# A change to a kernel

A Trainium2 kernel in raw Bass. Each change is traced through the code before it is run; then its result is given, and at the end why.

## The inputs

From the reference program:

~~~python
D_MODEL = 2048
BATCH = 1
SEQ = 512
DEPTH = 2
DEC_BATCH = 8
DEC_SEQ = 4
PAST_LEN = 1024
PAGE_SIZE = 128
N_A_LAYERS = DEPTH // 2
N_B_LAYERS = DEPTH - N_A_LAYERS
D_RNN = (D_MODEL * 5) // 4
LRU_BLOCK = 256
N_LRU_BLOCKS = D_RNN // LRU_BLOCK
CONV_W = 4
LRU_C = 8.0
HEAD_DIM = 128
N_HEADS = D_MODEL // HEAD_DIM
KV_HEADS = 4
GROUP = N_HEADS // KV_HEADS
ATT_WIDTH = N_HEADS * HEAD_DIM
KV_WIDTH = KV_HEADS * HEAD_DIM
Q_BLOCK = 128
LOGIT_BIAS_INIT = -8.0
EPS = 1e-6
kernel_name = "yoco_rglru_stickbreaking_step"
~~~

The reference program's inputs, by name, type and shape:

~~~text
x_prompt: float32 [1, 512, 2048]
x_sample: float32 [8, 4, 2048]
cache_k: float32 [80, 128, 4, 128]
cache_v: float32 [80, 128, 4, 128]
state_conv: float32 [8, 1, 3, 2560]
state_h: float32 [8, 1, 2560]
page_table: int32 [8, 8]
g_pre: float32 [2, 2048]
g_post: float32 [2, 2048]
a_w_in: float32 [1, 2048, 5120]
a_conv_w: float32 [1, 4, 2560]
a_conv_b: float32 [1, 2560]
a_w_r: float32 [1, 10, 256, 256]
a_b_r: float32 [1, 2560]
a_w_i: float32 [1, 10, 256, 256]
a_b_i: float32 [1, 2560]
a_lambda: float32 [1, 2560]
a_w_out: float32 [1, 2560, 2048]
kv_norm: float32 [2048]
w_k: float32 [2048, 512]
w_v: float32 [2048, 512]
b_w_in: float32 [1, 2048, 4096]
b_logit: float32 [1, 16]
b_w_out: float32 [1, 2048, 2048]
~~~

## The kernel

This version passes the check below. Parts that the changes do not touch are left out, as marked.

~~~python
from contextlib import ExitStack
import concourse.bass as bass
from concourse import mybir
F32 = mybir.dt.float32
F32R = mybir.dt.float32r
I32 = mybir.dt.int32
ALU = mybir.AluOpType
ACT = mybir.ActivationFunctionType
P = 128
D = 2048
KD = D // P
SEQ = 512
NB, NT = 8, 4
NS = NB * NT
TOK = SEQ + NS
HALF = TOK // 2
RNN = 2560
KR = RNN // P
BLK = 256
NBLK = RNN // BLK
CW = 4
SW = CW - 1
LRU_C = 8.0
DH = 128
NH, NKV, GRP = 16, 4, 4
KVW = NKV * DH
PAGE = 128
NPAGE = 8
EPS = 1e-6
SCALE = DH ** -0.5
UT = 8
ROW_CW, ROW_CB, ROW_BR, ROW_BI, ROW_LAM, ROW_SC, ROW_SH = 0, 4, 5, 6, 7, 8, 8 + NB * SW
CROWS = ROW_SH + NB
ST_CP, ST_HP, ST_CS, ST_HS = 0, SW, SW + 1, SW + 1 + NB * SW
SCOLS = ST_HS + NB
# ... lines 36 to 51 left out
        self.eng, self.sem, self.origin, self.local = eng, sem, 0, 0
    def done(self, ins):
        ins.then_inc(self.sem, 1)
        self.local += 1
        self.eng.wait_ge(self.sem, self.origin + self.local)
    def loop(self, i, first, per):
        self.start, self.per = self.origin + self.local, per
        self.origin, self.local = (i - first) * per + self.start, 0
    def leave(self, rounds):
        assert self.local == self.per, self.local
        self.origin, self.local = self.start + rounds * self.per, 0
def build(nc, a, out):
    ctx = ExitStack()
    with ctx:
        def sem(name):
            return ctx.enter_context(nc.semaphore(name))
        base = (nc.sbuf_base + 31) // 32 * 32 if isinstance(nc.sbuf_base, int) else 0
        at = [base]
        def sb(name, shape, dt=F32, offset=None):
            size = 4
            for n in shape[1:]:
                size *= n
            if offset is None:
                offset = at[0]
                at[0] += (size + 31) // 32 * 32
            return nc.alloc_sbuf_tensor_at(name, list(shape), dt, offset=offset), offset
        U, U_AT = sb("U", [P, 40, TOK], F32R)
        Y, Y_AT = sb("Y", [P, KR, TOK])
        raw, _ = sb("raw", [P, 2, UT, P])
        WS, _ = sb("WS", [P, 2, 2, UT, P], F32R)
        GW, GW_AT = sb("GW", [P, 2, 2, BLK])
        GWS, GWS_AT = sb("GWS", [P, 2, 2, 2, BLK], F32R)
        T, T_AT = sb("T", [P, 12, 572])
        RS, _ = sb("RS", [P, TOK])
        CH, _ = sb("CH", [P, KR, CROWS])
        C8, _ = sb("C8", [P, 2, KR])
        SM, _ = sb("SM", [P, 8, KR])
        GN, _ = sb("GN", [P, KD, 5])
        SO, _ = sb("SO", [P, KR, SCOLS])
        IDN, _ = sb("IDN", [P, P])
        ONE, _ = sb("ONE", [P, P])
        TRI, _ = sb("TRI", [P, 2, P], F32R)
        MSK, _ = sb("MSK", [P, 2 * P])
        BIAS, _ = sb("BIAS", [P, NH])
        QS, _ = sb("QS", [P, NH * NS])
        KST, _ = sb("KST", [P, NKV, NS])
        VST, _ = sb("VST", [P, KVW])
        PT, _ = sb("PT", [1, NB * NPAGE], I32)
        KVP, _ = sb("KVP", [P, 4, SEQ], F32R, offset=GWS_AT)
        KPG, _ = sb("KPG", [P, 2, NB, KVW], offset=U_AT)
        VPG, _ = sb("VPG", [P, 2, NB, KVW], offset=U_AT + 2 * NB * KVW * 4)
# ... lines 103 to 111 stand in the diff
        xT = nc.dram_tensor("scratch_x", (KD, P, TOK), F32, kind="Internal").ap()
        x1T = nc.dram_tensor("scratch_x1", (KD, P, TOK), F32, kind="Internal").ap()
        masks = sem("masks")
# ... lines 115 to 172 left out
        d_exp = sem("d_exp")
        d_at = sem("d_at")
        d_pv_b = sem("d_pv_b")
# ... lines 176 to 183 stand in the diff
        unit_done = sem("unit_done")
        strip_out = sem("strip_out")
        ident = sem("ident")
        ones = sem("ones")
        rows_t = sem("rows_t")
        rows_c = sem("rows_c")
        lam_abs = sem("lam_abs")
        x_t = sem("x_t")
        x_out = sem("x_out")
        x_high = sem("x_high")
        x_low = sem("x_low")
        x_sq = sem("x_sq")
        sq_sum = sem("sq_sum")
        x_kept = [sem(f"x_kept{n}") for n in range(4)]
        ms_done = sem("ms_done")
        ms_out = sem("ms_out")
        ms_root = sem("ms_root")
        gw_in = sem("gw_in")
        gw_high = sem("gw_high")
        gw_low = sem("gw_low")
# ... lines 204 to 217 left out
        dve_step = sem("dve_step")
# ... lines 219 to 228 left out
        def d_weights(rows):
            return T[0:rows, 4, 0:SEQ].rearrange("p (b k x) -> p k b x", k=NKV, b=NB)
        def d_bank(b):
# ... lines 232 to 239 stand in the diff
        w_i = a["a_w_i"].rearrange("l g (t p) n -> (l g) p t n", p=P)
        def y_slot(kt, part):
# ... lines 242 to 283 stand in the diff
            with sp.Fori(1, NBLK) as i:
                load_block(i, False)
            def load_pair_b(i):
                for s in range(2):
                    t0 = 0
                    for u, tiles in enumerate(B_TILES):
# ... lines 290 to 295 left out
            def reload(src, kept, o):
                if kept:
                    sp.wait_ge(x1_kept, 16 * KD)
                else:
                    sp.wait_ge(x_kept[o % 4], 16 * (o // 4 + 1))
# ... lines 301 to 369 left out
            for n in range(4):
                sp.wait_ge(yt_out, 4 * n + 4)
                sp.wait_ge(yt_out_s, 4 * n + 4)
                cols = slice(n * SEQ, (n + 1) * SEQ)
# ... lines 374 to 379 left out
        def _(pool):
# ... lines 381 to 384 left out
            pool.memset(ONE[:], 1.0).then_inc(ones, 1)
# ... lines 386 to 396 left out
            def fold(of, m, slot, gain):
                pool.wait_ge(unit_in[slot], of * 8 + 16 * (m // 2 + 1))
                g = GN[:, slot * UT:(slot + 1) * UT, gain:gain + 1].to_broadcast([P, UT, P])
                pool.tensor_tensor(raw[:, slot], raw[:, slot], g, ALU.mult).then_inc(w_fold, 1)
            def add_square(n, par, norm_no, first):
                pool.wait_ge(x_sq, n + 1)
                sq = T[:, 4 + par, 0:TOK]
                if first:
                    if norm_no:
                        pool.wait_ge(ms_done, norm_no)
                    ins = pool.tensor_copy(T[:, 6, 0:TOK], sq)
                else:
                    pool.wait_ge(sq_sum, n)
# ... lines 410 to 426 stand in the diff
                                               (T[:, 10, 0:SEQ], VST[0:NS, bass.ds(k * DH, DH)], v_stored, v_p, v_s))[which]
                pool.dma_start(to[0].rearrange("(t p) k d -> p t k d", p=P)[:, :, bass.ds(k, 1), :]
                               .rearrange("p t o d -> p t (o d)"), tile.rearrange("p (t d) -> p t d", t=4)).then_inc(sem_, 16)
                pool.dma_start(to_s.rearrange("b t k d -> (b t) k d")[:, bass.ds(k, 1), :]
# ... lines 431 to 457 left out
            pool.wait_ge(q_low, NH)
            pool.memset(OA[:], 0.0)
            for b in (6, 7):
# ... lines 461 to 470 stand in the diff
                pe.matmul(psum, w_hi, x_hi, start=first, stop=False)
                pe.matmul(psum, w_hi, x_lo, start=False, stop=False)
                return pe.matmul(psum, w_lo, x_hi, start=False, stop=last)
            def unit(m, slot, s, tiles, hi_of, lo_of, first, last, wait_tile=None, halfway=None):
                pe.wait_ge(w_low, m + 1)
                for c, kt in enumerate(tiles):
                    if halfway is not None and c == 2:
                        halfway()
                    if wait_tile is not None:
                        wait_tile(kt)
                    for h in range(2):
                        cols = slice(h * HALF, (h + 1) * HALF)
                        ins = three_pass(PS[:, s % 2, h, 0:HALF], WS[:, slot, 0, c, :], WS[:, slot, 1, c, :],
                                         U[:, hi_of(kt), cols], U[:, lo_of(kt), cols],
                                         first and c == 0, last and c == len(tiles) - 1)
                ins.then_inc(unit_done, 1)
            def x_hi(kt):
                return kt
# ... lines 489 to 529 stand in the diff
                    pe.wait_ge(ms_out, 1)
                for o in range(2):
                    for g in range(2):
# ... lines 533 to 535 left out
                        for k in range(2):
                            for h in range(2):
                                cols = slice(h * HALF, (h + 1) * HALF)
# ... lines 539 to 545 left out
            def pair_b(i, first):
                for s in range(2):
                    pe.wait_ge(strip_out, i * 2 + (SB0 + s - 1))
                    t0 = 0
                    for u, tiles in enumerate(B_TILES):
                        def wait_tile(kt):
                            pe.wait_ge(y_low, kt + 1)
# ... lines 553 to 560 left out
            for n in range(5):
                if n >= 2:
                    pe.wait_ge(st_out, n - 1)
# ... lines 564 to 570 stand in the diff
                a_ = k * 16 + (4 * g + s)
                q0, j = FIRST_Q[s], 3 - s
                if s == 0:
# ... lines 574 to 579 left out
                three_pass(zs[:, s % 2, q0:SEQ], KVP[:, 0, j * P:(j + 1) * P], KVP[:, 1, j * P:(j + 1) * P],
                           U[:, 32 + 2 * (g % 2), q0:SEQ], U[:, 33 + 2 * (g % 2), q0:SEQ], True, True).then_inc(qk_done, 1)
# ... lines 582 to 609 left out
            def turn_kv(k, which):
# ... lines 611 to 620 left out
                pe.transpose(zs[0:NS, 1, 0:P], T[:, 6 + which, SEQ:TOK], IDN[:]).then_inc(kv_t, 1)
            def pair(k, off, att=None, tail=None, turn=False, units=True, first=False):
                for s in range(4):
# ... lines 624 to 633 left out
                    if units:
                        if s % 2 == 0:
                            pe.wait_ge(strip_out, k * 10 + (SD0 + off // 2 + s // 2 - 1))
                        def wait_tile(kt):
                            pe.wait_ge(x1_low, kt + 1)
                        unit(k * 20 + (D0 + off + s), s % 2, s // 2, range(s % 2 * UT, (s % 2 + 1) * UT), x_hi, x_lo,
# ... lines 640 to 646 stand in the diff
                        pv(*tail, 3)
                    if turn and s < 2:
                        turn_kv(k, s)
# ... lines 650 to 702 left out
            def d_step(n, slot, pages, before=None, first=False):
# ... lines 704 to 710 left out
                for b in range(NB):
# ... lines 712 to 714 left out
                    for k in range(NKV):
                        cols = slice(k * P + b * 16, k * P + b * 16 + 16)
# ... lines 717 to 738 left out
            def pair_e(i, first):
                for s in range(4):
                    if s % 2 == 0:
                        pe.wait_ge(strip_out, i * 2 + (SE0 + s // 2 - 1))
                    def wait_tile(kt):
                        pe.wait_ge(y2_low, kt + 1)
                    unit(i * 4 + (E0 + s), s % 2, s // 2, range(s % 2 * UT, (s % 2 + 1) * UT), x_hi, x_lo,
                         s % 2 == 0, s % 2 == 1, wait_tile if first and s < 2 else None)
# ... lines 747 to 753 stand in the diff
                pe.wait_ge(y_sum, o + 1)
                if o >= 2:
                    pe.wait_ge(yt_out, o - 1)
                    pe.wait_ge(yt_out_s, o - 1)
                for t in range(4):
                    pe.transpose(Z[:, o % 2, 0, t * P:(t + 1) * P], Y[:, o, t * P:(t + 1) * P], IDN[:])
# ... lines 760 to 768 stand in the diff
                    act.wait_ge(unit_in[slot], n * 16 + 16)
                nc.scalar.activation(WS[:, slot, 0, 0:tiles, :], raw[:, slot, 0:tiles, :], ACT.Copy).then_inc(w_high, 1)
# ... lines 771 to 792 stand in the diff
                    act.wait_ge(y_done, i * 2)
                for j in range(2):
                    nc.scalar.activation(T[:, 8 + j, 0:TOK], T[:, 4 + j, 0:TOK], ACT.Tanh,
                                         scale=C8[:, 1, bass.ds(i * 2 + j, 1)]).then_inc(decay, 1)
                for j in range(2):
                    nc.scalar.activation(T[:, 4 + j, 0:TOK], T[:, 4 + j, 0:TOK], ACT.Exp,
                                         scale=C8[:, 0, bass.ds(i * 2 + j, 1)]).then_inc(decay, 1)
            def chain_root(i):
                for j in range(2):
                    act.wait_ge(q_ready, i * 2 + (j + 1))
                    nc.scalar.activation(T[:, 10 + j, 0:TOK], T[:, 10 + j, 0:TOK], ACT.Sqrt).then_inc(q_root, 1)
            def sigmoid_gate(i, j):
                act.wait_ge(strip_out, i * 4 + (3 + j))
                nc.scalar.activation(T[:, j, SW:SW + TOK], Y[:, bass.ds(i * 2 + j, 1), :].rearrange("p o n -> p (o n)"),
# ... lines 807 to 813 stand in the diff
                    if s == 1:
                        act.wait_ge(gw_in, i * 32 + 32)
                        if not first:
                            act.wait_ge(gates_done, i * 4)
                        nc.scalar.activation(GWS[:, 0], GW[:], ACT.Copy).then_inc(gw_high, 1)
                    if s == 2 and not first:
                        chain_root(i - 1)
                    if s in (3, 5):
                        j = (s - 3) // 2
                        act.wait_ge(xc_ready, i * 2 + (j + 1))
                        nc.scalar.activation(U[:, 32 + 2 * j, :], T[:, 2 + j, 0:TOK], ACT.Copy).then_inc(xc_high, 1)
# ... lines 825 to 829 left out
                for o in range(2):
                    for g in range(2):
                        act.wait_ge(gates_done, i * 4 + (2 * o + g + 1))
                        nc.scalar.activation(
                            T[:, 4 + 2 * g + o, 0:TOK].rearrange("p (a n) -> p a n", a=2), Z[:, g, :, 0:HALF],
                            ACT.Sigmoid, bias=CH[:, bass.ds(i * 2 + o, 1), ROW_BR + g].rearrange("p o -> p o")).then_inc(gates_out, 1)
# ... lines 836 to 838 left out
            def y_split(kt):
                act.wait_ge(y_done, kt + 1)
                if kt == 2:
                    act.wait_ge(unit_done, A_UNITS)
                nc.scalar.activation(U[:, y_slot(kt, 0), :], Y[:, kt, :], ACT.Copy).then_inc(y_high, 1)
            chain_decay(NBLK - 1)
            for kt in range(8):
                y_split(kt)
            high(B0 + 1, 1, (B0 + 1) // 2)
            chain_root(NBLK - 1)
# ... lines 849 to 855 stand in the diff
                    if not (first and n == 0):
                        high(i * 6 + (B0 + n + 1), (n + 1) % 2, i * 3 + (B0 + n + 1) // 2, B_TILES[(n + 1) % 3],
# ... lines 858 to 866 stand in the diff
            pair_b(KD // 2 - 1, False, True)
            root(1)
            high(D0 + 1, 1, (D0 + 1) // 2, folded=True)
# ... lines 870 to 876 stand in the diff
                a_ = k * 16 + (4 * g + s)
                q = slice(FIRST_Q[s], SEQ)
                act.wait_ge(z_out, a_ + 1)
                if not (isinstance(a_, int) and a_ == 0):
                    act.wait_ge(sp_ready, a_)
                steps.done(nc.scalar.activation(T[:, 1, q], T[:, 0, q], ACT.Abs))
                steps.done(nc.scalar.activation(T[:, 1, q], T[:, 1, q], ACT.Exp, scale=-1.0))
                nc.scalar.activation(T[:, 1, q], T[:, 1, q], ACT.Ln, bias=1.0).then_inc(l_ready, 1)
            def exp_arg(k, g, s):
# ... lines 886 to 890 left out
                nc.scalar.activation(T[:, 4, q], T[:, 3, q], ACT.Exp).then_inc(at_exp, 1)
            def at_split(k, g, s):
# ... lines 893 to 897 left out
                nc.scalar.activation(U[:, 38, q], T[:, 4, q], ACT.Copy).then_inc(at_high, 1)
# ... lines 899 to 914 left out
            def pair(k, off, g=None, att=None, tail=None, gate=None, turn=False, units=True, first=False, last=False):
                for s in range(4):
# ... lines 917 to 929 left out
                    before = (*att, s - 1) if att and s else (*tail, 3) if tail and s == 0 else None
# ... lines 931 to 977 left out
            def d_exps(n, rows):
# ... lines 979 to 990 left out
                nc.scalar.activation(KVP[:, 0, :], T[:, 2, q], ACT.Copy).then_inc(d_high, 1)
# ... lines 992 to 994 left out
                nc.scalar.activation(d_weights(rows), d_columns(T[0:rows, 3, q]), ACT.Exp).then_inc(d_exp, 1)
            d_exps(0, NS)
            with act.Fori(1, NPAGE + 1) as n:
                steps.loop(n, 1, 2)
                for b in range(0, NB, 2):
# ... lines 1000 to 1002 left out
                    nc.scalar.activation(KPT[:, b % 4, :], d_bank(b), ACT.Copy).then_inc(kp_even, 1)
# ... lines 1004 to 1006 left out
            for o in range(KD):
                nc.scalar.activation(U[:, o, :], Y[:, o, :], ACT.Copy).then_inc(y2_high, 1)
            def pair_e(i, first, last):
                for s in range(4):
                    if not (first and s == 0) and not (last and s == 3):
# ... lines 1012 to 1020 stand in the diff
            pair_e(KD // 2 - 1, False, True)
            root(3)
            for o in range(KD):
                act.wait_ge(yt_done, o + 1)
                nc.scalar.activation(YO[:, 0:4, o * P:(o + 1) * P], Z[:, o % 2, 0, :].rearrange("p (t n) -> p t n", t=4),
                                     ACT.Copy).then_inc(yt_out, 1)
        @block.vector
        def _(dve):
            steps = Steps(dve, dve_step)
            V = nc.vector
            def low(m, slot, tiles=UT):
# ... lines 1032 to 1066 stand in the diff
            steps.done(V.reciprocal(s2, s_))
            steps.done(V.tensor_tensor(s_, s2, e, ALU.mult))
            steps.done(V.tensor_tensor(s2, s_, s_, ALU.mult))
            steps.done(V.tensor_scalar(q, s2, 1.0 / 19, None, ALU.mult))
            for n in (17, 15, 13, 11, 9, 7, 5, 3):
                steps.done(V.scalar_tensor_tensor(q, q, 1.0 / n, s2, ALU.add, ALU.mult))
# ... lines 1073 to 1077 left out
            def norm(k):
                ms, y, t = T[:, 7, 0:TOK], T[:, 8, 0:TOK], T[:, 9, 0:TOK]
                dve.wait_ge(ms_done, k + 1)
                V.tensor_scalar(halves(ms), Z[:, 0, :, 0:HALF], 1.0 / D, EPS, ALU.mult, ALU.add).then_inc(ms_out, 1)
                dve.wait_ge(ms_root, k + 1)
                steps.done(V.reciprocal(RS[:], y))
                steps.done(V.tensor_tensor(t, RS[:], RS[:], ALU.mult))
# ... lines 1085 to 1095 stand in the diff
                return CH[:, bass.ds(i * 2 + j, 1), row]
# ... lines 1097 to 1103 stand in the diff
                V.tensor_copy(smp[:, :, 0:SW], CH[:, bass.ds(i * 2 + j, 1), ROW_SC:ROW_SH]
                              .rearrange("p o (b w) -> p (o b) w", w=SW))
                ins = V.tensor_tensor(smp[:, :, SW:SW + NT],
                                      ps[:, 1, SEQ - HALF:HALF].rearrange("p (b t) -> p b t", t=NT),
                                      RS[:, SEQ:TOK].rearrange("p (b t) -> p b t", t=NT), ALU.mult)
                ins.then_inc(strip_out, 1)
                dve.wait_ge(strip_out, i * 4 + (j + 1))
# ... lines 1111 to 1123 left out
            def out_gate(i, j):
                dve.wait_ge(unit_done, i * 8 + (4 + 2 * (j + 1)))
                V.tensor_tensor(halves(y_tile(i, j)), PS[:, j % 2, :, 0:HALF], halves(RS[:]), ALU.mult).then_inc(strip_out, 1)
# ... lines 1127 to 1133 left out
            def one_minus_a2(i):
                dve.wait_ge(decay, i * 4 + 4)
                for j in range(2):
# ... lines 1137 to 1139 left out
                    V.scalar_tensor_tensor(q, q, 1.0, T[:, 8 + j, 0:TOK], ALU.add, ALU.mult).then_inc(q_ready, 1)
            def recur(i, j):
# ... lines 1142 to 1149 left out
                steps.done(V.tensor_tensor(b0, b0, SM[:, 5, 0:NB], ALU.add))
                steps.done(V.tensor_tensor_scan(h, av, b, 0.0, ALU.mult, ALU.add))
                st = SO[:, bass.ds(i * 2 + j, 1), :].rearrange("p o c -> p (o c)")
                V.tensor_copy(st[:, ST_HP:ST_HP + 1], h[:, SEQ - 1:SEQ])
                V.tensor_copy(st[:, ST_HS:SCOLS], h[:, SEQ:TOK].rearrange("p (b t) -> p b t", t=NT)[:, :, NT - 1])
# ... lines 1155 to 1161 stand in the diff
                        gated_input(i - 1)
                    if s == 1:
                        dve.wait_ge(gw_high, i + 1)
                        V.tensor_tensor(GWS[:, 1], GW[:], GWS[:, 0].bitcast(F32), ALU.subtract).then_inc(gw_low, 1)
# ... lines 1166 to 1171 left out
                    if s == 5:
                        for j in range(2):
                            dve.wait_ge(xc_high, i * 2 + (j + 1))
                            V.tensor_tensor(U[:, 33 + 2 * j, :], T[:, 2 + j, 0:TOK], U[:, 32 + 2 * j, :].bitcast(F32),
                                            ALU.subtract).then_inc(xc_low, 1)
# ... lines 1177 to 1276 left out
            def pair(k, off, g=None, att=None, tail=None, gate=None, turn=False, units=True, first=False):
                for s in range(4):
                    before = (*att, s - 1) if att and s else (*tail, 3) if tail and s == 0 else None
# ... lines 1280 to 1450 left out
    arrays, ins = {}, {}
# ... lines 1452 to 1454 left out
        ins[name] = nc.dram_tensor(f"in_{name}_dram", x.shape, _mybir.dt.from_np(x.dtype), kind="ExternalInput").ap()
# ... lines 1456 to 1460 left out
~~~

## The check

Each version is built for the chip and then run in the instruction-level simulator with its race detector on. The run must end, and the outputs must be finite and agree with the reference within bounds. A version can fail by a data race, a semaphore race, a deadlock, NaN or inf, wrong values, a read of memory that it has not written, or a refusal by the build. The simulator fills memory that was never written with NaN and refuses most reads of bytes that still belong to an earlier tile.

## Change 1, to the kernel above

~~~diff
--- before.py
+++ after.py
@@ -103,9 +103,12 @@
         KPT, _ = sb("KPT", [P, 4, KVW], offset=U_AT + 4 * NB * KVW * 4)
         OA, _ = sb("OA", [NKV * GRP * NT, 6, KVW], offset=U_AT + (4 * NB + 4) * KVW * 4)
         YO, _ = sb("YO", [P, 5, D], offset=U_AT)
+        WSX, _ = sb("WSX", [P, 2, 2, UT, P], F32R, offset=U_AT + 32 * TOK * 4)
+        SSQ, _ = sb("SSQ", [P, 4, 5])
+        RT, _ = sb("RT", [P, 5, 5])
         xin, _ = sb("xin", [P, 5, D], offset=Y_AT)
         prow, _ = sb("prow", [CROWS, RNN], offset=GW_AT)
-        grow, _ = sb("grow", [5, D], offset=U_AT + 32 * TOK * 4)
+        grow, _ = sb("grow", [5, D], offset=U_AT + 20 * TOK * 4)
         srow, _ = sb("srow", [SCOLS, RNN], offset=GW_AT)
         PS = ctx.enter_context(nc.psum_tensor("PS", [P, 2, 2, 512], F32))
         Z = ctx.enter_context(nc.psum_tensor("Z", [P, 2, 2, 512], F32))
@@ -176,8 +179,13 @@
         d_sum_b = sem("d_sum_b")
         d_turned = sem("d_turned")
         d_out = sem("d_out")
-        x_in = [sem(f"x_in{t}") for t in range(5)]
+        x_in = [sem(f"x_in{c}") for c in range(4)]
+        x_in_s = sem("x_in_s")
+        gains_in = sem("gains_in")
         rows_in = sem("rows_in")
+        ssq_clear = sem("ssq_clear")
+        ssq_done = sem("ssq_done")
+        diag_ready = sem("diag_ready")
         unit_in = [sem("unit_in0"), sem("unit_in1")]
         w_high = sem("w_high")
         w_low = sem("w_low")
@@ -232,8 +240,8 @@
             return PS[:, b % 4 // 2, b % 2, :]
         def halves(ap):
             return ap.rearrange("p (a n) -> p a n", a=2)
-        def strip_psum(s):
-            return PS[:, s % 2, :, 0:HALF]
+        def z_flat(f):
+            return Z[:, f % 2].rearrange("p a n -> p (a n)")[:, 0:TOK]
         w_in_a = a["a_w_in"].rearrange("l (t p) n -> p (l t) n", p=P)
         w_out_a = a["a_w_out"].rearrange("l (t p) n -> p (l t) n", p=P)
         w_r = a["a_w_r"].rearrange("l g (t p) n -> (l g) p t n", p=P)
@@ -242,42 +250,46 @@
             n = 2 * kt + part
             return 36 + n if n < 4 else n - 4
         FIRST_Q = (2 * P, 2 * P, P, 0)
+        FIRST_SPLITS = (0, 2, 8, 9)
         def y_one(ap):
             return ap.rearrange("p o n -> p (o n)")
         @block.sync
         def _(sp):
-            for t in range(4):
-                sp.dma_start(xin[:, t, :], a["x_prompt"][0, t * P:(t + 1) * P, :]).then_inc(x_in[t], 16)
-            sp.dma_start(xin[0:NS, 4, :], a["x_sample"].rearrange("b t d -> (b t) d")).then_inc(x_in[4], 16)
-            sp.dma_start(grow[0:2, :], a["g_pre"]).then_inc(rows_in, 16)
-            sp.dma_start(grow[2:4, :], a["g_post"]).then_inc(rows_in, 16)
-            sp.dma_start(grow[4:5, :], a["kv_norm"].rearrange("(o n) -> o n", o=1)).then_inc(rows_in, 16)
-            sp.dma_start(prow[0:4, :], a["a_conv_w"][0]).then_inc(rows_in, 16)
-            for row, name in ((ROW_CB, "a_conv_b"), (ROW_BR, "a_b_r"), (ROW_BI, "a_b_i"), (ROW_LAM, "a_lambda")):
-                sp.dma_start(prow[row:row + 1, :], a[name]).then_inc(rows_in, 16)
-            sp.dma_start(prow[ROW_SC:ROW_SH, :], a["state_conv"].rearrange("b l w n -> (b l w) n")).then_inc(rows_in, 16)
-            sp.dma_start(prow[ROW_SH:CROWS, :], a["state_h"].rearrange("b l n -> (b l) n")).then_inc(rows_in, 16)
+            sp.dma_start(grow[0:2, :], a["g_pre"]).then_inc(gains_in, 16)
+            sp.dma_start(grow[2:4, :], a["g_post"]).then_inc(gains_in, 16)
+            sp.dma_start(grow[4:5, :], a["kv_norm"].rearrange("(o n) -> o n", o=1)).then_inc(gains_in, 16)
+            def load_x(c):
+                cols = slice(c * 4 * P, (c + 1) * 4 * P)
+                sp.dma_start(xin[:, 0:4, cols], a["x_prompt"][0].rearrange("(t p) d -> p t d", p=P)[:, :, cols])\
+                    .then_inc(x_in[c], 16)
             def load_unit(m, slot, src, tiles=UT, reused=True):
                 if reused:
                     sp.wait_ge(w_low, m - 1)
                 sp.dma_start(raw[:, slot, 0:tiles, :], src).then_inc(unit_in[slot], 16)
+            def load_gates(i, first):
+                if first:
+                    sp.wait_ge(rows_c, 2)
+                else:
+                    sp.wait_ge(gw_low, i)
+                sp.dma_start(GW[:, 0, :, :], w_r[bass.ds(i, 1)].rearrange("o p t n -> p (o t) n")).then_inc(gw_in, 16)
+                sp.dma_start(GW[:, 1, :, :], w_i[bass.ds(i, 1)].rearrange("o p t n -> p (o t) n")).then_inc(gw_in, 16)
             def load_block(i, first):
                 for s, col in enumerate((0, P, RNN, RNN + P)):
-                    for u in range(2):
-                        load_unit(i * 8 + 2 * s + u, u,
-                                  w_in_a[:, u * UT:(u + 1) * UT, bass.ds(i * BLK + col, P)],
-                                  reused=not first or s > 0)
-                    if s == 0:
-                        if first:
-                            sp.wait_ge(rows_c, 4)
-                        else:
-                            sp.wait_ge(gw_low, i)
-                        sp.dma_start(GW[:, 0, :, :], w_r[bass.ds(i, 1)].rearrange("o p t n -> p (o t) n")).then_inc(gw_in, 16)
-                        sp.dma_start(GW[:, 1, :, :], w_i[bass.ds(i, 1)].rearrange("o p t n -> p (o t) n")).then_inc(gw_in, 16)
-                    if s == 0 and first:
-                        for f in range(KD):
-                            sp.wait_ge(x_out, f + 1)
-                            sp.dma_start(xT[f], T[:, f % 4, 0:TOK]).then_inc(x_kept[f % 4], 16)
+                    if not (first and s < 2):
+                        for u in range(2):
+                            load_unit(i * 8 + 2 * s + u, u, w_in_a[:, u * UT:(u + 1) * UT, bass.ds(i * BLK + col, P)])
+                    if s == (2 if first else 0):
+                        load_gates(i, first)
+            def load_first(u):
+                for s in range(2):
+                    load_unit(2 * u + s, s, w_in_a[:, u * UT:(u + 1) * UT, s * P:(s + 1) * P], reused=u > 0)
+            load_x(0)
+            sp.dma_start(xin[0:NS, 4, :], a["x_sample"].rearrange("b t d -> (b t) d")).then_inc(x_in_s, 16)
+            load_first(0)
+            load_x(1)
+            load_first(1)
+            load_x(2)
+            load_x(3)
             sp.dma_start(BIAS[:], a["b_logit"].to_broadcast([P, NH])).then_inc(bias_in, 16)
             sp.dma_start(PT[:], a["page_table"].rearrange("b n -> (b n)").rearrange("(o n) -> o n", o=1)).then_inc(pt_in, 16)
             load_block(0, True)
@@ -410,17 +422,18 @@
                     ins = pool.tensor_tensor(T[:, 6, 0:TOK], T[:, 6, 0:TOK], sq, ALU.add)
                 ins.then_inc(sq_sum, 1)
             for f in range(KD):
-                add_square(f, f % 2, 0, f == 0)
+                pool.wait_ge(x_out, f + 1)
+                pool.dma_start(xT[f], T[:, f % 4, 0:TOK]).then_inc(x_kept[f % 4], 16)
             for n in range(2):
-                add_square(KD + n, n, 1, n == 0)
+                add_square(n, n, 1, n == 0)
             with pool.Fori(1, KD // 2 - 1) as i:
                 for n in range(2):
-                    add_square(i * 2 + (KD + n), n, 1, False)
+                    add_square(i * 2 + n, n, 1, False)
             for n in range(2):
-                add_square(2 * KD - 2 + n, n, 1, False)
+                add_square(KD - 2 + n, n, 1, False)
                 fold(0, D0 + n, n, G_KV)
             for o in range(KD):
-                add_square(2 * KD + o, o % 2, 2, o == 0)
+                add_square(KD + o, o % 2, 2, o == 0)
             k_p, v_p, k_s, v_s = out[4], out[5], out[8], out[9]
             def store_kv(k, which):
                 tile, small, sem_, to, to_s = ((T[:, 9, 0:SEQ], T[0:NS, 11, 0:DH], k_stored, k_p, k_s),
@@ -461,10 +474,10 @@
                 ins = pool.memset(value_sums(b), 0.0)
             ins.then_inc(d_cleared, 1)
             for n in range(2):
-                add_square(3 * KD + n, n, 3, n == 0)
+                add_square(2 * KD + n, n, 3, n == 0)
             with pool.Fori(1, KD // 2) as i:
                 for n in range(2):
-                    add_square(i * 2 + (3 * KD + n), n, 3, False)
+                    add_square(i * 2 + (2 * KD + n), n, 3, False)
         @block.tensor
         def _(pe):
             def three_pass(psum, w_hi, w_lo, x_hi, x_lo, first, last):
@@ -489,41 +502,60 @@
             def x_lo(kt):
                 return KD + kt
             pe.wait_ge(ident, 1)
-            pe.wait_ge(rows_in, 16 * 10)
+            pe.wait_ge(gains_in, 16 * 3)
+            for t in range(KD):
+                ins = pe.transpose(PS[:, 1, 0, t * 5:(t + 1) * 5], grow[:, t * P:(t + 1) * P], IDN[0:5, 0:5])
+            ins.then_inc(rows_t, 1)
+            pe.wait_ge(rows_in, 16 * 7)
             for t in range(KR):
                 ins = pe.transpose(PS[:, 0, t // 10, (t % 10) * CROWS:(t % 10 + 1) * CROWS],
                                    prow[:, t * P:(t + 1) * P], IDN[0:CROWS, 0:CROWS])
             ins.then_inc(rows_t, 1)
-            for t in range(KD):
-                ins = pe.transpose(PS[:, 1, 0, t * 5:(t + 1) * 5], grow[:, t * P:(t + 1) * P], IDN[0:5, 0:5])
-            ins.then_inc(rows_t, 1)
-            for f in range(KD):
+            def turn_x(f):
                 if f >= 2:
                     pe.wait_ge(x_out, f - 1)
+                if f % 4 == 0:
+                    pe.wait_ge(x_in[f // 4], 16)
                 for t in range(4):
-                    if f == 0:
-                        pe.wait_ge(x_in[t], 16)
                     pe.transpose(Z[:, f % 2, 0, t * P:(t + 1) * P], xin[:, t, f * P:(f + 1) * P], IDN[:])
                 if f == 0:
-                    pe.wait_ge(x_in[4], 16)
+                    pe.wait_ge(x_in_s, 16)
                 pe.transpose(Z[:, f % 2, 1, 0:NS], xin[0:NS, 4, f * P:(f + 1) * P], IDN[0:NS, 0:NS]).then_inc(x_t, 1)
+            def first_tile(kt):
+                pe.wait_ge(x_low, kt + 1)
+                if kt == 0:
+                    pe.wait_ge(w_low, 2)
+                    pe.wait_ge(rows_c, 3)
+                if kt == UT:
+                    pe.wait_ge(w_low, 4)
+                w = WS if kt < UT else WSX
+                for s in range(2):
+                    for h in range(2):
+                        cols = slice(h * HALF, (h + 1) * HALF)
+                        ins = three_pass(PS[:, s, h, 0:HALF], w[:, s, 0, kt % UT, :], w[:, s, 1, kt % UT, :],
+                                         U[:, kt, cols], U[:, KD + kt, cols], kt == 0, kt == KD - 1)
+                    if kt % UT == UT - 1:
+                        ins.then_inc(unit_done, 1)
+            for f in range(KD):
+                turn_x(f)
+                if f >= 2:
+                    first_tile(f - 2)
+            first_tile(KD - 2)
+            pe.wait_ge(ones, 1)
+            pe.wait_ge(diag_ready, 1)
+            for t in range(4):
+                pe.matmul(Z[:, 0, 0, t * P:(t + 1) * P], ONE[:], T[:, 6, t * P:(t + 1) * P], start=True, stop=True)
+            pe.matmul(Z[:, 0, 1, 0:NS], ONE[0:NS, :], T[0:NS, 7, 0:NS], start=True, stop=True).then_inc(ms_done, 1)
+            first_tile(KD - 1)
             def norm_sums(k, acc):
                 for h in range(2):
                     ins = pe.matmul(Z[:, 0, h, 0:HALF], ONE[:], acc[:, h * HALF:(h + 1) * HALF], start=True, stop=True)
                 ins.then_inc(ms_done, 1)
             def block_a(i, first):
-                for s in range(4):
-                    if not (first and s < 2):
-                        pe.wait_ge(strip_out, i * 4 + (s - 1))
+                for s in range(2 if first else 0, 4):
+                    pe.wait_ge(strip_out, i * 4 + (s - 1))
                     for u in range(2):
-                        def wait_tile(kt):
-                            pe.wait_ge(x_low, kt + 1)
-                        unit(i * 8 + (2 * s + u), u, s, range(u * UT, (u + 1) * UT), x_hi, x_lo,
-                             u == 0, u == 1, wait_tile if first and s == 0 else None)
-                    if first and s == 0:
-                        pe.wait_ge(ones, 1)
-                        pe.wait_ge(sq_sum, KD)
-                        norm_sums(0, T[:, 6, 0:TOK])
+                        unit(i * 8 + (2 * s + u), u, s, range(u * UT, (u + 1) * UT), x_hi, x_lo, u == 0, u == 1)
                 pe.wait_ge(gw_low, i + 1)
                 pe.wait_ge(xc_low, i * 2 + 2)
                 if first:
@@ -564,7 +596,7 @@
                 for t in range(4):
                     ins = pe.transpose(Z[0:SCOLS, 1, n % 2, t * P:(t + 1) * P], SO[:, 4 * n + t, :], IDN[:])
                 ins.then_inc(st_t, 1)
-            pe.wait_ge(sq_sum, 2 * KD)
+            pe.wait_ge(sq_sum, KD)
             norm_sums(1, T[:, 6, 0:TOK])
             zs, later_sum, o_sum = Z[:, 0], Z[:, 1, 0], Z[:, 1, 1]
             def qk(k, g, s):
@@ -640,7 +672,7 @@
                              s % 2 == 0, s % 2 == 1, wait_tile if first and s < 2 else None,
                              between if att else None)
                         if first and s == 1:
-                            pe.wait_ge(sq_sum, 3 * KD)
+                            pe.wait_ge(sq_sum, 2 * KD)
                             pe.wait_ge(ms_out, 2)
                             norm_sums(2, T[:, 6, 0:TOK])
                     if s == 0 and tail:
@@ -747,7 +779,7 @@
             pair_e(0, True)
             with pe.Fori(1, KD // 2) as i:
                 pair_e(i, False)
-            pe.wait_ge(sq_sum, 4 * KD)
+            pe.wait_ge(sq_sum, 3 * KD)
             norm_sums(3, T[:, 6, 0:TOK])
             pe.wait_ge(ms_out, 4)
             for o in range(KD):
@@ -760,9 +792,8 @@
                 pe.transpose(Z[0:NS, o % 2, 1, 0:P], Y[:, o, SEQ:TOK], IDN[:]).then_inc(yt_done, 1)
         @block.scalar
         def _(act):
-            def high(m, slot, n, tiles=UT, before=True, folded=False):
-                if before:
-                    act.wait_ge(unit_done, m - 1)
+            def high(m, slot, n, tiles=UT, done=None, folded=False):
+                act.wait_ge(unit_done, m - 1 if done is None else done)
                 if folded:
                     act.wait_ge(w_fold, m + (1 - D0))
                 else:
@@ -771,22 +802,46 @@
             def root(k):
                 act.wait_ge(ms_out, k + 1)
                 nc.scalar.activation(T[:, 8, 0:TOK], T[:, 7, 0:TOK], ACT.Sqrt).then_inc(ms_root, 1)
+            def root0():
+                act.wait_ge(ms_out, 1)
+                nc.scalar.activation(RT[:, 1, :], RT[:, 0, :], ACT.Sqrt).then_inc(ms_root, 1)
             steps = Steps(act, act_step)
-            act.wait_ge(rows_c, 1)
-            steps.done(nc.scalar.activation(SM[:, 0, :], CH[:, :, ROW_LAM], ACT.Abs))
-            nc.scalar.activation(SM[:, 1, :], SM[:, 0, :], ACT.Exp, scale=-1.0).then_inc(lam_abs, 1)
-            high(0, 0, 0, before=False)
-            high(1, 1, 0, before=False)
-            act.wait_ge(rows_c, 2)
-            for f in range(KD):
+            act.dma_start(prow[0:4, :], a["a_conv_w"][0]).then_inc(rows_in, 16)
+            for row, name in ((ROW_CB, "a_conv_b"), (ROW_BR, "a_b_r"), (ROW_BI, "a_b_i"), (ROW_LAM, "a_lambda")):
+                act.dma_start(prow[row:row + 1, :], a[name]).then_inc(rows_in, 16)
+            act.dma_start(prow[ROW_SC:ROW_SH, :], a["state_conv"].rearrange("b l w n -> (b l w) n")).then_inc(rows_in, 16)
+            act.dma_start(prow[ROW_SH:CROWS, :], a["state_h"].rearrange("b l n -> (b l) n")).then_inc(rows_in, 16)
+            def square_x(c, t):
+                rows = NS if t == 4 else P
+                n = 5 * c + t
+                if n >= 2:
+                    act.wait_ge(ssq_done, n - 1)
+                nc.scalar.activation(T[0:rows, 4 + n % 2, 0:4 * P], xin[0:rows, t, c * 4 * P:(c + 1) * 4 * P], ACT.Square,
+                                     accum_out=SSQ[0:rows, c, t:t + 1]).then_inc(ssq_done, 1)
+            def x_split(f):
                 act.wait_ge(x_out, f + 1)
                 nc.scalar.activation(U[:, f, :], T[:, f % 4, 0:TOK], ACT.Copy,
                                      scale=GN[:, f, G_PRE0:G_PRE0 + 1]).then_inc(x_high, 1)
-                if f >= 2:
-                    act.wait_ge(sq_sum, f - 1)
-                nc.scalar.activation(T[:, 4 + f % 2, 0:TOK], T[:, f % 4, 0:TOK], ACT.Square).then_inc(x_sq, 1)
-            high(2, 0, 1)
-            root(0)
+            act.wait_ge(rows_c, 1)
+            act.wait_ge(ssq_clear, 1)
+            for c in range(4):
+                for n in range(4):
+                    x_split(4 * c + n)
+                    square_x(c, n)
+                    if 4 * c + n in FIRST_SPLITS:
+                        m = FIRST_SPLITS.index(4 * c + n)
+                        act.wait_ge(unit_in[m % 2], 16 * (m // 2 + 1))
+                        ws = (WS, WSX)[m // 2]
+                        nc.scalar.activation(ws[:, m % 2, 0], raw[:, m % 2], ACT.Copy).then_inc(w_high, 1)
+                if c == 0:
+                    act.wait_ge(x_in_s, 16)
+                square_x(c, 4)
+            root0()
+            high(4, 0, 2, done=2)
+            high(5, 1, 2, done=2)
+            act.wait_ge(rows_c, 3)
+            steps.done(nc.scalar.activation(SM[:, 0, :], CH[:, :, ROW_LAM], ACT.Abs))
+            nc.scalar.activation(SM[:, 1, :], SM[:, 0, :], ACT.Exp, scale=-1.0).then_inc(lam_abs, 1)
             def chain_decay(i):
                 act.wait_ge(gates_out, i * 4 + 4)
                 if not (isinstance(i, int) and i == 0):
@@ -807,7 +862,9 @@
                                      ACT.Sigmoid).then_inc(sg_ready, 1)
             def block_a(i, first):
                 for s in range(8):
-                    if not (first and s < 2):
+                    if first and s == 4:
+                        high(6, 0, 3)
+                    elif not (first and s < 6):
                         high(i * 8 + (s + 1), (s + 1) % 2, i * 4 + (s + 1) // 2)
                     if s == 0 and not first:
                         chain_decay(i - 1)
@@ -849,7 +906,8 @@
             for kt in range(8, KR):
                 y_split(kt)
             def square(n, par, src):
-                act.wait_ge(sq_sum, n - 1)
+                if not isinstance(n, int) or n >= 2:
+                    act.wait_ge(sq_sum, n - 1)
                 nc.scalar.activation(T[:, 4 + par, 0:TOK], src, ACT.Square).then_inc(x_sq, 1)
             def pair_b(i, first, last):
                 for n in range(6):
@@ -858,9 +916,9 @@
                              folded=last and n == 5)
                     if n == 4:
                         act.wait_ge(strip_out, i * 2 + (SB0 + 1))
-                        square(i * 2 + KD, 0, y_one(Y[:, bass.ds(i * 2, 1), :]))
+                        square(i * 2, 0, y_one(Y[:, bass.ds(i * 2, 1), :]))
                 act.wait_ge(strip_out, i * 2 + (SB0 + 2))
-                square(i * 2 + (KD + 1), 1, y_one(Y[:, bass.ds(i * 2 + 1, 1), :]))
+                square(i * 2 + 1, 1, y_one(Y[:, bass.ds(i * 2 + 1, 1), :]))
             pair_b(0, True, False)
             with act.Fori(1, KD // 2 - 1) as i:
                 pair_b(i, False, False)
@@ -870,7 +928,7 @@
             for o in range(KD):
                 act.wait_ge(x1_sum, o + 1)
                 nc.scalar.activation(U[:, o, :], Y[:, o, :], ACT.Copy).then_inc(x1_high, 1)
-                square(2 * KD + o, o % 2, Y[:, o, :])
+                square(KD + o, o % 2, Y[:, o, :])
             high(D0 + 2, 0, 0, folded=True)
             root(2)
             def exp_logits(k, g, s):
@@ -1012,9 +1070,9 @@
                         high(i * 4 + (E0 + s + 1), (s + 1) % 2, i * 2 + (E0 + s + 1) // 2)
                     if s == 3:
                         act.wait_ge(strip_out, i * 2 + (SE0 + 1))
-                        square(i * 2 + 3 * KD, 0, y_one(Y[:, bass.ds(i * 2, 1), :]))
+                        square(i * 2 + 2 * KD, 0, y_one(Y[:, bass.ds(i * 2, 1), :]))
                 act.wait_ge(strip_out, i * 2 + (SE0 + 2))
-                square(i * 2 + (3 * KD + 1), 1, y_one(Y[:, bass.ds(i * 2 + 1, 1), :]))
+                square(i * 2 + (2 * KD + 1), 1, y_one(Y[:, bass.ds(i * 2 + 1, 1), :]))
             pair_e(0, True, False)
             with act.Fori(1, KD // 2 - 1) as i:
                 pair_e(i, False, False)
@@ -1032,35 +1090,54 @@
                 dve.wait_ge(w_high, m + 1)
                 V.tensor_tensor(WS[:, slot, 1, 0:tiles, :], raw[:, slot, 0:tiles, :],
                                 WS[:, slot, 0, 0:tiles, :].bitcast(F32), ALU.subtract).then_inc(w_low, 1)
+            V.memset(SSQ[:], 0.0).then_inc(ssq_clear, 1)
             dve.wait_ge(rows_t, 1)
+            V.tensor_copy(GN[:], PS[:, 1, 0, 0:5 * KD].rearrange("p (t c) -> p t c", c=5)).then_inc(rows_c, 1)
+            dve.wait_ge(rows_t, 2)
             for n in range(2):
                 V.tensor_copy(CH[:, 10 * n:10 * n + 10, :], PS[:, 0, n, 0:10 * CROWS]
-                              .rearrange("p (t c) -> p t c", c=CROWS)).then_inc(rows_c if n else dve_step, 1)
-                if not n:
-                    steps.local += 1
-            dve.wait_ge(rows_t, 2)
-            V.tensor_copy(GN[:], PS[:, 1, 0, 0:5 * KD].rearrange("p (t c) -> p t c", c=5)).then_inc(rows_c, 1)
-            V.memset(T[:, 0:1, 0:1], 0.0).then_inc(rows_c, 1)
-            V.memset(T[:, 1:2, 0:1], 0.0).then_inc(rows_c, 1)
-            low(0, 0)
-            low(1, 1)
-            dve.wait_ge(rows_c, 4)
+                              .rearrange("p (t c) -> p t c", c=CROWS)).then_inc(rows_c, 1)
+            dve.wait_ge(rows_c, 1)
+            def x_copy(f):
+                dve.wait_ge(x_t, f + 1)
+                if f >= 4:
+                    dve.wait_ge(x_kept[f % 4], 16 * (f // 4))
+                V.tensor_copy(T[:, f % 4, 0:TOK], z_flat(f)).then_inc(x_out, 1)
             def x_rest(f):
                 dve.wait_ge(x_high, f + 1)
-                dve.wait_ge(x_out, f + 1)
                 V.scalar_tensor_tensor(U[:, KD + f, :], T[:, f % 4, 0:TOK], GN[:, f, G_PRE0:G_PRE0 + 1],
                                        U[:, f, :].bitcast(F32), ALU.mult, ALU.subtract).then_inc(x_low, 1)
             for f in range(KD):
-                xt = T[:, f % 4, 0:TOK]
-                dve.wait_ge(x_t, f + 1)
-                if f >= 4:
-                    dve.wait_ge(x_kept[f % 4], 16 * (f // 4))
-                    dve.wait_ge(x_sq, f - 3)
-                steps.done(V.tensor_copy(xt[:, 0:SEQ], Z[:, f % 2, 0, :]))
-                V.tensor_copy(xt[:, SEQ:TOK], Z[:, f % 2, 1, 0:NS]).then_inc(x_out, 1)
+                x_copy(f)
                 if f:
                     x_rest(f - 1)
+                if f in FIRST_SPLITS:
+                    m = FIRST_SPLITS.index(f)
+                    dve.wait_ge(w_high, m + 1)
+                    ws = (WS, WSX)[m // 2]
+                    V.tensor_tensor(ws[:, m % 2, 1], raw[:, m % 2], ws[:, m % 2, 0].bitcast(F32), ALU.subtract).then_inc(w_low, 1)
             x_rest(KD - 1)
+            ms, y, r, t = (RT[:, n, :] for n in range(4))
+            dve.wait_ge(ssq_done, 20)
+            steps.done(V.tensor_tensor(SSQ[:, 0:2, :], SSQ[:, 0:2, :], SSQ[:, 2:4, :], ALU.add))
+            steps.done(V.tensor_tensor(ms, SSQ[:, 0, :], SSQ[:, 1, :], ALU.add))
+            V.tensor_scalar(ms, ms, 1.0 / D, EPS, ALU.mult, ALU.add).then_inc(ms_out, 1)
+            dve.wait_ge(ms_root, 1)
+            steps.done(V.reciprocal(r, y))
+            steps.done(V.tensor_tensor(t, r, r, ALU.mult))
+            steps.done(V.tensor_tensor(t, t, ms, ALU.mult))
+            steps.done(V.tensor_scalar(t, t, -0.5, 1.5, ALU.mult, ALU.add))
+            steps.done(V.tensor_tensor(r, r, t, ALU.mult))
+            for n in range(4):
+                V.tensor_scalar(T[:, 6, n * P:(n + 1) * P], IDN[:], r[:, n:n + 1], None, ALU.mult)
+            V.tensor_scalar(T[0:NS, 7, 0:NS], IDN[0:NS, 0:NS], r[0:NS, 4:5], None, ALU.mult).then_inc(diag_ready, 1)
+            dve.wait_ge(ms_done, 1)
+            steps.done(V.tensor_copy(RS[:], z_flat(0)))
+            for n in range(4):
+                dve.wait_ge(x_kept[n], 16 * (KD // 4))
+            steps.done(V.memset(T[:, 0:2, 0:SW], 0.0))
+            low(4, 0)
+            low(5, 1)
             dve.wait_ge(lam_abs, 1)
             e, s_, s2, q = (SM[:, n, :] for n in (1, 2, 3, 4))
             steps.done(V.tensor_scalar(s_, e, 2.0, None, ALU.add))
@@ -1085,11 +1162,6 @@
                 steps.done(V.tensor_tensor(t, t, ms, ALU.mult))
                 steps.done(V.tensor_scalar(t, t, -0.5, 1.5, ALU.mult, ALU.add))
                 steps.done(V.tensor_tensor(RS[:], RS[:], t, ALU.mult))
-            low(2, 0)
-            norm(0)
-            for n in range(4):
-                dve.wait_ge(x_kept[n], 16 * (KD // 4))
-            steps.done(V.memset(T[:, 0:2, 0:SW], 0.0))
             def y_tile(i, j):
                 return Y[:, bass.ds(i * 2 + j, 1), :].rearrange("p o n -> p (o n)")
             def param(i, j, row):
@@ -1097,7 +1169,7 @@
             def branch(i, j):
                 xp, xc = T[:, j, :], T[:, 2 + j, 0:TOK]
                 ps = PS[:, j % 2]
-                dve.wait_ge(unit_done, i * 8 + 2 * (j + 1))
+                dve.wait_ge(unit_done, 3 + j if isinstance(i, int) and i == 0 else i * 8 + 2 * (j + 1))
                 V.tensor_tensor(xp[:, SW:SW + HALF], ps[:, 0, 0:HALF], RS[:, 0:HALF], ALU.mult)
                 V.tensor_tensor(xp[:, SW + HALF:XPS], ps[:, 1, 0:SEQ - HALF], RS[:, HALF:SEQ], ALU.mult)
                 smp = xp[:, XPS:XPW].rearrange("p (b w) -> p b w", w=SW + NT)
@@ -1155,7 +1227,9 @@
                 V.tensor_tensor(y_tile(i, j), y_tile(i, j), h, ALU.mult).then_inc(y_done, 1)
             def block_a(i, first):
                 for s in range(8):
-                    if not (first and s < 2):
+                    if first and s == 4:
+                        low(6, 0)
+                    elif not (first and s < 6):
                         low(i * 8 + (s + 1), (s + 1) % 2)
                     if s == 0 and not first:
                         silu(i - 1, 1)
~~~

### Trace

1. Hunks in order.
   - Allocation: new WSX over U tiles 32 and up, SSQ and RT; grow moves to U tile 20.
   - Semaphores: x_in per column chunk, plus x_in_s, gains_in, ssq_clear, ssq_done, diag_ready.
   - Helper: strip_psum goes, z_flat comes.
   - SP: gains first, x in four column chunks, units 0 to 3 early, gates after units 4 and 5.
   - Pool: stores xT; squares renumbered from 0.
   - PE: gain rows first, turn_x interleaved with first_tile, a diagonal matmul for RS, waits renumbered.
   - ACT: prow DMAs, square_x with accum_out, first splits, root0, done= waits, high(6) at s == 4.
   - DVE: new preamble, RS from the diagonal, branch waits 3 + j, low(6) at s == 4.

2. Space. U 87040, Y 43520, raw 8192, WS 16384, GW 4096, GWS 8192 and T 27456 make 194880 bytes. RS 2176, CH 3200, C8 160, SM 640, GN 320, SO 2880, IDN 512, ONE 512, TRI 1024, MSK 1024, BIAS 64, QS 2048, KST 512, VST 2048 and PT 256 bring 212256. SSQ takes 96 and RT 128, so 212480. The Trainium skill's SBUF page gives 224 KiB less 16 KiB, which is 212992. That leaves 512 bytes less whatever base adds; base is not printed. It fits on the printed numbers, with a small residual risk.

3. Overlaps. A U tile is 2176 bytes. WSX starts at 69632, takes 16384 and ends at 86016, below 87040. The split x uses tiles 0 to 31, so WSX is clear of it. grow takes 8192 bytes from tile 20, so tiles 20 to 23, which are x_low targets for f = 4 to 7. DVE passes `dve.wait_ge(rows_t, 1)`, which follows the grow transposes, before any x_rest. Does xc_high in U[32] destroy WSX while PE reads it? Tiles 32 and 33 lie in slot 0, whose last read carries unit_done 3; branch(0,0) waits for 3 before xc_ready. Tile 35 reaches slot 1, but its write follows xc_ready 2 and so unit_done 4. Ordered.

4. Preamble PSUM. GN comes from PS[1,0], CH from PS[0,0] and PS[0,1]. rows_c reads 1 after GN, 2 and 3 after the CH halves, all from DVE. ACT waits for 1 before using GN and for 3 before ROW_LAM. first_tile(0) waits for 3, so no bank is overwritten early. SP overwrites prow with GW after rows_c 2; the first CH copy followed rows_t 2, so all prow transposes had finished. DVE's own later CH reads follow lam_abs, which ACT raises after its wait for 3. rows_in has 1 + 4 + 2 = 7 DMAs, matching 16 * 7; gains_in has 3.

5. x loop. f = 0: PE waits x_in[0] and x_in_s, fills Z[0], raises x_t 1. x_copy reads 544 contiguous columns, 512 from one bank and 32 from the next, all written. f = 2: turn_x waits x_out 1. f = 4: x_copy overwrites T[0]. Its readers were the Pool DMA (x_kept[0] at 16), x_split(0) (x_high 1 was waited for in x_rest(0)) and x_rest(0) itself, whose x_low 1 PE waits for in first_tile(0), before it raises the x_t 5 that x_copy(4) waits for. The dropped x_sq wait has no reader left, since squares now read xin. f = 15 behaves alike, and x_rest(15) ends the loop. The removed x_out wait in x_rest is implied by x_high, which ACT raises after x_out.

6. Can the first splits deadlock? SP issues x0, units 0 and 1, x1, then unit 2 after w_low 1. That comes from DVE at f = 0 after ACT's split of m = 0. Unit 3 needs w_low 2, from f = 2, which needs only x0. x2 and x3 follow, so f = 8 and 9 get data and m = 2, 3 are split into WSX. PE needs w_low 2 in first_tile(0), issued after turn_x(2), and w_low 4 in first_tile(8), issued after turn_x(10). Both producers need only earlier transposes. No cycle.

7. square_x. For c, t it reads a chunk whose x_in PE waited for before x_out 4c+1, which x_split(4c) waits on; sample rows have the x_in_s wait. n = 2 waits ssq_done 1 before reusing T[4]; n = 19 waits for 18. SSQ is cleared under ssq_clear, so rows 32 to 127 of column 4 are zero and yield EPS, not NaN. DVE waits ssq_done 20. Summing four chunks gives each token's whole sum of squares, with token t*P + p in the same place as the load.

8. Diagonal. r lies in RT, ordered by steps.done. T[6] and T[7] are written with IDN times r; the last instruction raises diag_ready. IDN reaches DVE through rows_t after PE's wait on ident. ones transposed times a diagonal gives r broadcast over 128 partitions: 4 × 128 columns in bank Z[0,0], 32 in Z[0,1]. Z[0] was last read by x_copy(14), before diag_ready. The four start matmuls share a bank, but each is complete in itself; by the PSUM page first_mm clears bits, not data, so earlier columns stay.

9. Is Z[0] protected while RS is copied? The gate matmuls wait `ms_out` 1, which now comes before that copy, so this wait no longer covers it. They also wait `xc_low` i*2 + 2 = 2, from DVE instructions behind the completed `steps.done(V.tensor_copy(RS[:], z_flat(0)))`. Covered by another line.

10. Unit counts. first_tile gives unit_done 1, 2 at kt = 7 and 3, 4 at kt = 15. high(4) and high(5) wait for 2, when all WS reads are done, and unit_in at 48, the third load of each slot. high(6) waits unit_done 5, which frees slot 0, and high(7) waits 6. low(6) pairs with w_high 7. Unit 4 needs strip_out 1 and w_low 5. The exact lines where DVE calls branch are left out, so that interleaving is unshown; of unit 4's needs, w_low 5 comes earlier in the printed parts. SP loads 6 after w_low 5, already met by low(4).

11. Gates. GW loads after units 4 and 5 of block 0, whose waits are w_low 3 and 4; gw_in reaches 32 before ACT's split. Later blocks use gw_low i as printed.

12. Renumbered squares. Pool n runs 0 to 15, 16 to 31, 32 to 47, and PE waits at 16, 32, 48. square(0) and square(1) skip the wait; square(2) waits sq_sum 1. First copies wait ms_done 1, 2, 3, protecting T[6] from PE's reads, the diagonal's included. norm(0)'s single ms_out and ms_root increments are replaced one for one. Reload's x_kept thresholds still match four DMAs per semaphore.

13. Y overlays xin. out_gate(0,0) waits unit_done 6, long after ssq_done 20 and PE's transposes. The memset of T[0:2] waits all x_kept at 64. Both are safe.

14. No fault was found. The riskiest new access is the RS copy from Z[0] against the first gate matmul, closed by `pe.wait_ge(xc_low, i * 2 + 2)`. What remains is the narrow space and the hidden block lines. The forecast is a pass.

Verdict before the run: it passes the check (chance of passing: 82 in 100).

### Result

The version passed the check. It also gave the right result on a Trainium2 chip.

## Why change 1 passed

A near version failed with a data race:

~~~text
PsumBankConflict: PSUM bank conflict (core 0): DVE READ(PS) and the earlier PE WRITE(PS) both use PSUM bank 0, partitions 0-31, and nothing orders them: the earlier instruction is PE instruction #304 and engine DVE is only synchronized with PE instructions through #301.
Prior Instruction I-2328 :  PE Matmult out=[dt.float32@PS_set:[[2048, 128], [1, 272]]] in=[dt.float32r@U_49_set+8160:[[21760, 128], [1, 272]], dt.float32r@WSX_77_set+1920:[[4096, 128], [1, 128]]] start_tensor_calc=False stop_tensor_calc=True tile_size=(128, 128) tile_position=(0, 0) 
[cut]
~~~

From that version to this one (the hunks that bear on the fault; 4 others are left out):

~~~diff
--- before.py
+++ after.py
@@ -1169,5 +1170,5 @@
                 xp, xc = T[:, j, :], T[:, 2 + j, 0:TOK]
                 ps = PS[:, j % 2]
-                dve.wait_ge(unit_done, i * 8 + 2 * (j + 1))
+                dve.wait_ge(unit_done, 3 + j if isinstance(i, int) and i == 0 else i * 8 + 2 * (j + 1))
                 V.tensor_tensor(xp[:, SW:SW + HALF], ps[:, 0, 0:HALF], RS[:, 0:HALF], ALU.mult)
                 V.tensor_tensor(xp[:, SW + HALF:XPS], ps[:, 1, 0:SEQ - HALF], RS[:, HALF:SEQ], ALU.mult)
~~~

The most fragile place is the first read of the strip sums. `first_tile` accumulates both strips tile by tile and raises `unit_done` in a new order: strips 0 and 1 reach 1 and 2 at tile 7 and only 3 and 4 at tile 15. The old threshold `i * 8 + 2 * (j + 1)` would give 2 for strip 0 in block 0, met halfway through the sum. The new `3 + j if isinstance(i, int) and i == 0` waits for each strip's last matmul.

The near version kept the old threshold. Its message names a DVE read of PS bank 0 against PE #304. Operand offset 8160 is 15 * 544, so tile 15. WSX offset 1920 is 1024 + 7 * 128, slot 0's low weights: the third pass of strip 0, half 0. The DVE side is likely the first `branch` read. DVE was synchronized through #301, likely the matmul carrying `ms_done`, just before these three passes.

The message's rule is that nothing may leave two engines unordered on one bank and partitions. The PSUM page calls such overlap a collision error on the chip.

In the kernel before the change, strip 0's units finished at `unit_done` 2, so the old formula was right.

The trace in hindsight. The forecast was right. Step 10 counted the new order, 1, 2 at kt = 7 and 3, 4 at kt = 15, and step 3 cited the wait for 3, but only for the U and WSX overlap. No step tested DVE's PS read against the last accumulating matmuls, and step 14 named the RS copy as riskiest instead. Step 12 closed the square renumbering.

Step 3 on `xc_ready`, step 10 on where `branch` is called and step 9 on the gate matmuls leaned on left-out lines. The pass settles step 2's doubt: the allocation fits with the unprinted base. It also settles step 10's doubt that the hidden interleaving might deadlock.

To carry over. When a change interleaves accumulation groups so that their completion increments arrive in a new order, recount every consumer's threshold against the last matmul of the group it reads, the first loop trip included.
